# A change to a kernel

A Trainium2 kernel in Tile. Each change is traced through the code before it is run; then its result is given, and at the end why.

## The inputs

From the reference program:

~~~python
D_MODEL = 1024
BATCH = 1
SEQ = 256
DEPTH = 1
MEM_LEN = 256
SSM_WIDTH = 512
SSM_GROUP = 16
SSM_GROUPS = SSM_WIDTH // SSM_GROUP
SSM_STATE = 64
DSA_HEADS = 8
DSA_HEAD_DIM = 64
IDX_HEADS = 4
IDX_DIM = 64
IDX_TOPK_MAX = 256
Q_BLOCK = 128
MEM_HEADS = 4
MEM_HEAD_DIM = 128
N_BRANCHES = 3
ROPE_THETA = 10000.0
N_GROUPS = 4
EXPERTS_PER_GROUP = 8
N_EXPERTS = N_GROUPS * EXPERTS_PER_GROUP
TOP_K_EXPERTS = 2
EXPERT_FF = 512
EPS = 1e-6
IN_SPLITS = (SSM_WIDTH, DSA_HEADS * DSA_HEAD_DIM, DSA_HEAD_DIM, DSA_HEAD_DIM, IDX_HEADS * IDX_DIM, IDX_DIM, IDX_HEADS, MEM_HEADS * MEM_HEAD_DIM, N_BRANCHES * D_MODEL)
IN_COLS = sum(IN_SPLITS)
kernel_name = 'hybrid_s5_dsa_memxattn_hmoe'
F32 = jnp.float32
~~~

The reference program's inputs, by name, type and shape:

~~~text
x: float32 [1, 256, 1024]
mem: float32 [1, 256, 1024]
positions: int32 [1, 256]
g_mix: float32 [1, 1024]
g_mem: float32 [1, 1024]
w_in: float32 [1, 1024, 5060]
lam_re: float32 [1, 32, 64]
lam_im: float32 [1, 32, 64]
log_dt: float32 [1, 32]
b_re: float32 [1, 32, 64, 16]
b_im: float32 [1, 32, 64, 16]
c_re: float32 [1, 32, 16, 64]
c_im: float32 [1, 32, 16, 64]
d_skip: float32 [1, 512]
w_glu: float32 [1, 512, 512]
g_q: float32 [1, 64]
g_k: float32 [1, 64]
g_qm: float32 [1, 128]
g_km: float32 [1, 128]
w_mem_kv: float32 [1, 1024, 1024]
w_up_ssm: float32 [1, 512, 1024]
w_up_dsa: float32 [1, 512, 1024]
w_up_mem: float32 [1, 512, 1024]
w_out: float32 [1, 1024, 1024]
g_ffn: float32 [1, 1024]
w_group: float32 [1, 1024, 4]
b_group: float32 [1, 4]
w_expert: float32 [1, 1024, 32]
b_expert: float32 [1, 4, 8]
w_gate: float32 [1, 32, 1024, 512]
w_up: float32 [1, 32, 1024, 512]
w_down: float32 [1, 32, 512, 1024]
~~~

## The kernel

This version passes the check below. Parts that the changes do not touch are left out, as marked.

~~~python
from contextlib import ExitStack
import numpy as np
import concourse.bass as bass
import concourse.tile as tile
from concourse import mybir
from concourse._compat import with_exitstack
F32 = mybir.dt.float32
F32R = mybir.dt.float32r
BF16 = mybir.dt.bfloat16
I32 = mybir.dt.int32
I16 = mybir.dt.int16
U16 = mybir.dt.uint16
AF = mybir.ActivationFunctionType
ALU = mybir.AluOpType
AX = mybir.AxisListType
PSUM = bass.MemoryType.PSUM
D = 1024
T = 256
EPS = 1e-6
NE = 32
FF = 512
CAP = 32
TWO_PI = 6.283185307179586
PI_LO = 3.1415925
MAGIC = 12582912.0
# ... lines 26 to 28 left out
RSQRT_MAGIC = float(0x5F3759DF)
NEG = -3.0e38
MARK = -3.4e38
THR = -3.35e38
MS = 128.0 ** -0.5
SLOT = 2048
PAR = dict(ord=('qm', 'km', 'vm'), ra=1.0, rm=1.0, ring=(1, 2, 15, 23, 22), b=[2.6], pg=(3,), pm=4, ml=3, a0=8.0, s0=0.0, m0=5.0, warm=9, warm2=5, warm3=[3, 1])
NSLOT = 25
GEN = (1, 2, 3, 4, 5, 6, 10, 11, 12, 16, 18, 21)
FIXED = [s for s in range(NSLOT) if s not in GEN]
def _offsets(widths):
    off, o = {}, 0
    for k, w in widths.items():
        off[k] = (o, o + w)
        o += w
    return off, o
_EARLY = dict(halfpi=1, mask4=4, dskip=4, lre=16, lim=16, ldt=16, inv=32, iota=256, ident=128, gq=64,
              gk=64, gqm=128, gkm=128)
_LATE = dict(gffn=8, gff=8, bias=36, wr=288, tri=128, ones=128)
E_OFF, E_END = _offsets(_EARLY)
L_OFF, L_END = _offsets(_LATE)
MISC = 7 * 256 - E_END - 16
@with_exitstack
def hybrid_kernel(ctx: ExitStack, tc: tile.TileContext, A: dict, out: bass.AP, dbg=None):
    nc = tc.nc
    dbg = dbg or {}
    V, G, S, PE, SP = nc.vector, nc.gpsimd, nc.scalar, nc.tensor, nc.sync
    def dump(name, ap):
        if name in dbg:
            SP.dma_start(dbg[name], ap)
    def dump_sum(name, hi, lo):
        if name in dbg:
            t = sl(23, 0, 1024, b=4, t=T)
            V.tensor_tensor(t, hi, lo, ALU.add)
            SP.dma_start(dbg[name], t)
    pool = ctx.enter_context(tc.tile_pool(name="pool", bufs=1))
    arena = pool.tile([128, len(FIXED), SLOT], F32, name="arena")
    cur = {}
    def new(s, dt=F32):
        if s in GEN:
            cur[s] = pool.tile([128, SLOT], dt, tag=f"s{s}", name=f"s{s}")
    early = pool.tile([128, E_END], F32, name="early")
    g8 = pool.tile([128, 2, 8], F32, name="g8")
    misc = pool.tile([128, MISC], F32, name="misc")
    used = [0]
    def mi(*shape):
        n = int(np.prod(shape))
        v = misc[:, used[0]:used[0] + n]
        used[0] += n
        assert used[0] <= MISC, used[0]
        return v if len(shape) == 1 else v.rearrange("p (a b) -> p a b", a=shape[0])
    def sl(s, off, n, /, **dims):
        v = (cur[s] if s in GEN else arena[:, FIXED.index(s)])[:, off:off + n]
        if dims:
            names = list(dims)
            v = v.rearrange("p (" + " ".join(names) + ") -> p " + " ".join(names), **{k: dims[k] for k in names[:-1]})
        return v
    def ec(k):
        return early[:, E_OFF[k][0]:E_OFF[k][1]]
    ident, iota, halfpi = ec("ident"), ec("iota"), ec("halfpi")
    pp = ExitStack()
    PJ = pp.enter_context(tc.tile_pool(name="PJ", bufs=3, space=PSUM))
    MM = pp.enter_context(tc.tile_pool(name="MM", bufs=1, space=PSUM))
    AT = pp.enter_context(tc.tile_pool(name="AT", bufs=2, space=PSUM))
    SS = pp.enter_context(tc.tile_pool(name="SS", bufs=2, space=PSUM))
    def ss():
        return SS.tile([128, 512], F32, tag="ss", name="ss")
    def pj():
        return PJ.tile([128, 512], F32, tag="pj", name="pj")
    def mm():
        return MM.tile([128, 512], F32, tag="mm", name="mm")
    def at():
        return AT.tile([128, 512], F32, tag="at", name="at")
    x_tok = sl(0, 0, 2048, t=2, d=D)
    for s_ in (1, 2, 3, 4):
        new(s_, F32R)
    for s_ in (5, 6, 16, 18, 21):
        new(s_)
    hT = [sl(s, 0, 2048, k=8, t=T) for s in (1, 2)]
    mT = [sl(s, 0, 2048, k=8, t=T) for s in (3, 4)]
    xT_raw, mT_raw = sl(5, 0, 2048, k=8, t=T), sl(6, 0, 2048, k=8, t=T)
    RAW, SPL = (7, 8, 9), (10, 11, 12)
    places = {"gd": 5, "gm": 3, "gs": 4, "yd": 6, "ym": 16, "ys": 21, "ysp": 18}
    made = {}
    def gate(n):
        if "g" + n not in made:
            new(places["g" + n])
            made["g" + n] = sl(places["g" + n], 0, 2048, t=2, d=D)
        return made["g" + n]
    def pair_of(n):
        if n not in made:
            new(places[n], F32R)
            made[n] = [sl(places[n], 1024 * i, 1024, k=4, t=T) for i in range(2)]
        return made[n]
    toks = [sl(*at_, 1024, t=2, c=512) for at_ in ((0, 0), (0, 1024), (13, 1024))]
    qT, qiT = sl(14, 0, 1024, k=4, t=T), sl(14, 1024, 512, k=2, t=T)
    kbd = sl(14, 1536, 512)
    a_tok, kibd, sneg = sl(15, 0, 904, t=2, c=452), sl(15, 904, 512), sl(15, 1416, 512, t=2, s=T)
    kmT, qmT = sl(16, 0, 1024, k=4, t=T), sl(16, 1024, 1024, k=4, t=T)
    vm, uT = sl(17, 0, 1024, t=2, c=512), sl(17, 1024, 1024, k=4, t=T)
    lC, lAB = sl(18, 0, 1024).rearrange("p (g k h) -> p g k h", g=16, k=2), \
        sl(18, 1024, 1024).rearrange("p (q w s) -> p q w s", q=4, w=2)
    mem_tok = sl(5, 0, 2048, t=2, d=D)
    sms = [sl(22, 1024 * i, 1024, h=4, s=T) for i in range(2)]
    PTs = [sl(23, 1024 * i, 1024).rearrange("p (k h q) -> p k h q", k=2, h=4) for i in range(2)]
    caus, cneg = sl(24, 0, 512, t=2, s=T), sl(24, 512, 512, t=2, s=T)
    Zp = [sl(24, 1024 + 512 * i, 512).rearrange("p (g r h) -> p g r h", g=16, r=2) for i in range(2)]
    SP.dma_start(g8, A["g8"])
    SP.dma_start(xT_raw[:, 0:2], A["xT"][:, 0:2])
    warm = sl(24, 0, 512).bitcast(BF16)
    G.memset(warm, 0.0)
    S.activation(warm[:, 512:513], warm[:, 0:1], AF.Copy, scale=1.0)
    wps = at()
    for _ in range(PAR["warm"]):
        PE.matmul(wps, lhsT=warm[:, 0:128], rhs=warm[:, 0:512], start=True, stop=True)
# ... lines 144 to 146 left out
    def job(name, lhs, srcs, w, evac):
        j = dict(name=name, lhs=lhs, srcs=srcs, w=w, evac=evac, kts=4 * len(srcs), w2={}, ps=None, done=False)
        jobs.append(j)
        for i in range(2 * len(srcs)):
            if i % 2 == 0:
                halves_q.append((j, i // 2))
            quarters.append((j, i, len(halves_q) - 1))
        return j
    nload = [0]
    def load_half(n):
        while nload[0] <= n and nload[0] < len(halves_q):
            j, i = halves_q[nload[0]]
            dst = sl(RAW[nload[0] % 3], 0, 4 * j["w"], k=4, w=j["w"])
            if nload[0] == 0:
                for k in range(0, 4, 2):
                    SP.dma_start(dst[:, k:k + 2], j["srcs"][i][:, k:k + 2])
                    if k == 0:
                        SP.dma_start(xT_raw[:, 2:4], A["xT"][:, 2:4])
            else:
                SP.dma_start(dst, j["srcs"][i])
            nload[0] += 1
# ... lines 168 to 173 left out
        src = sl(RAW[hc % 3], 2 * w * (i % 2), 2 * w)
# ... lines 175 to 182 left out
        j, i, _ = quarters[q]
# ... lines 184 to 189 left out
        for k, tt in [(k, tt) for tt in range(2) for k in range(2)] if last else \
# ... lines 191 to 202 left out
    rx, rm, rxh = mi(2), mi(2), mi(2)
    def scaled(dst, r):
        def ev(tt, ps):
            S.activation(dst[:, tt, :], ps, AF.Copy, scale=r[:, tt:tt + 1])
        return ev
    def gated(n, nh):
        def ev(tt, ps):
            S.activation(gate(n)[:, tt, 512 * nh:512 * nh + 512], ps, AF.Tanh, scale=rxh[:, tt:tt + 1])
        return ev
    def halves(ap):
        return [ap[:, 0:4, :], ap[:, 4:8, :]]
    mg = sl(20, 0, 2048, t=2, d=D)
    mgT = []
    tg = sl(19, 0, 1024, t=2, c=512)
    def merge(n, nh, first):
        def ev(tt, ps):
            gt = gate(n)[:, tt, 512 * nh:512 * nh + 512]
            m = mg[:, tt, 512 * nh:512 * nh + 512]
            if first:
                V.scalar_tensor_tensor(m, gt, 1.0, ps, ALU.add, ALU.mult)
            else:
                V.scalar_tensor_tensor(gt, gt, 1.0, ps, ALU.add, ALU.mult)
                (V if n == "m" else G).tensor_tensor(m, m, gt, ALU.add)
        return ev
    def glu_ev(tt, ps):
        S.activation(tg[:, tt, :], ps, AF.Tanh, scale=0.5)
    def out_ev(nh):
        def ev(tt, ps):
            xs = x_tok[:, tt, 512 * nh:512 * nh + 512]
            V.scalar_tensor_tensor(xs, ps, 0.5, xs, ALU.mult, ALU.add)
        return ev
# ... lines 234 to 241 left out
    def gates(n, b):
        return [job("g" + n, hT, halves(A["w_g"][2 * b + nh]), 512, gated(n, nh)) for nh in range(2)]
    def ups(n, b):
        return [job(n, lambda: pair_of("y" + n), [A["w_upb"][b, nh]], 512, merge(n, nh, n == "d")) for nh in range(2)]
# ... lines 246 to 262 left out
    def load_memory():
        mem_there["done"] = True
        SP.dma_start(mT_raw, A["memT"])
        SP.dma_start(mem_tok, A["mem"].rearrange("(t p) d -> p t d", p=128))
    def split_T(dst, raw, g):
        for k in range(8):
            yield 0.4
            S.activation(dst[0][:, k], raw[:, k], AF.Copy, scale=g[:, k:k + 1])
            V.scalar_tensor_tensor(dst[1][:, k], raw[:, k], g[:, k:k + 1], dst[0][:, k], ALU.mult, ALU.subtract)
    junk = mi(64).bitcast(BF16)
    junk_x = sl(23, 1536, 512).bitcast(BF16)
    def sumsq(dst, src):
        for tt in range(2):
            S.activation(junk_x, src[:, tt, :], AF.Square, accum_out=dst[:, tt:tt + 1])
    newton = mi(3, 16)
    newton_n = [0]
    def inv_sqrt(v, n):
        w = v.shape[1]
        b = newton_n[0] % 2
        newton_n[0] += 1
        h, y, t = (newton[:, i, 8 * b:8 * b + w] for i in range(3))
        V.tensor_scalar(v, v, 1.0 / n, EPS, ALU.mult, ALU.add)
        V.tensor_scalar(y.bitcast(I32), v.bitcast(I32), -0.5, RSQRT_MAGIC, ALU.mult, ALU.add)
        V.tensor_scalar_mul(h, v, -0.5)
        for i in range(3):
            V.tensor_tensor(t, y, y, ALU.mult)
            V.tensor_tensor(t, t, h, ALU.mult)
            V.scalar_tensor_tensor(v if i == 2 else y, t, 1.5, y, ALU.add, ALU.mult)
    for n_, _ in enumerate(split_T(hT, xT_raw, g8[:, 0])):
        if n_ in (1, 3):
            split(n_ // 2)
    sumsq(rx, x_tok)
    inv_sqrt(rx, D)
    V.tensor_scalar_mul(rxh, rx, 0.5)
    def reduce_angle(a, k):
        V.tensor_scalar(k, a, 1.0 / TWO_PI, MAGIC, ALU.mult, ALU.add)
        V.tensor_scalar(k, k, MAGIC, None, ALU.subtract)
        for c in (CW1, CW2, CW3):
            V.scalar_tensor_tensor(a, k, -c, a, ALU.mult, ALU.add)
        V.tensor_scalar(a, a, PI_LO, -PI_LO, ALU.min, ALU.max)
# ... lines 303 to 314 left out
        S.activation(cth, thk, AF.Sin, scale=-1.0, bias=halfpi)
# ... lines 316 to 351 left out
    rope_t = {}
    for n_, nm in enumerate("qki"):
        rope_t[nm] = [sl(23, 768 + 256 * n_ + 128 * i, 128, t=2, c=64) for i in range(2)]
    def positions():
        V.tensor_copy(pc_f, posc)
        def parts(src, n, o):
            r = src.bitcast(U16).rearrange("p (n two) -> p n two", two=2)
            s = src.bitcast(I16).rearrange("p (n two) -> p n two", two=2)
            lo, hi = sl(13, o, n), sl(13, o + n, n)
            V.tensor_copy(lo, r[:, :, 0])
            V.tensor_copy(hi, s[:, :, 1])
            return lo, hi
        prl, prh = parts(posr, T, 0)
        pcl, pch = parts(posc, 2, 512)
        for tt in range(2):
            d1, d2 = sl(13, 1024, 256), sl(13, 1280, 256)
            G.tensor_scalar(d1, prh, pch[:, tt:tt + 1], 65536.0, ALU.subtract, ALU.mult)
            G.tensor_scalar(d2, prl, pcl[:, tt:tt + 1], None, ALU.subtract)
            G.tensor_tensor(d1, d1, d2, ALU.add)
            V.tensor_scalar(caus[:, tt, :], d1, 0.0, None, ALU.is_le)
            V.tensor_scalar(cneg[:, tt, :], caus[:, tt, :], 1.0, -NEG, ALU.subtract, ALU.mult)
        yield 2.0
        ang, angk, sin_t, cos_t = (sl(23, 64 * i, 64, t=2, c=32) for i in range(4))
        for tt in range(2):
            V.tensor_scalar_mul(ang[:, tt, :], ec("inv"), pc_f[:, tt:tt + 1])
        reduce_angle(ang, angk)
        S.activation(sin_t, ang, AF.Sin)
        S.activation(angk, ang, AF.Abs)
        S.activation(cos_t, angk, AF.Sin, scale=-1.0, bias=halfpi)
        yield 0.8
        for nm, g in (("i", None), ("k", ec("gk")), ("q", ec("gq"))):
            C, Sn = rope_t[nm]
            if g is None:
                V.tensor_copy(C[:, :, 0:32], cos_t)
                V.tensor_copy(C[:, :, 32:64], cos_t)
                V.tensor_scalar_mul(Sn[:, :, 0:32], sin_t, -1.0)
                V.tensor_copy(Sn[:, :, 32:64], sin_t)
            else:
                g1 = g[:, 0:32].unsqueeze(1).to_broadcast([128, 2, 32])
                g2 = g[:, 32:64].unsqueeze(1).to_broadcast([128, 2, 32])
                V.tensor_tensor(C[:, :, 0:32], cos_t, g1, ALU.mult)
                V.tensor_tensor(C[:, :, 32:64], cos_t, g2, ALU.mult)
                V.scalar_tensor_tensor(Sn[:, :, 0:32], sin_t, -1.0, g2, ALU.mult, ALU.mult)
                V.tensor_tensor(Sn[:, :, 32:64], sin_t, g1, ALU.mult)
        yield 1.0
    def rope(dst, src, tab, tt, nh, tmp):
        C, Sn = tab[0][:, tt, :], tab[1][:, tt, :]
        t = tmp.rearrange("p (h d) -> p h d", d=64)[:, :nh, :]
        Sb = [Sn[:, 32 * i:32 * i + 32].unsqueeze(1).to_broadcast([128, nh, 32]) for i in range(2)]
        V.tensor_tensor(t[:, :, 0:32], src[:, :, 32:64], Sb[0], ALU.mult)
        V.tensor_tensor(t[:, :, 32:64], src[:, :, 0:32], Sb[1], ALU.mult)
        V.tensor_tensor(dst, src, C.unsqueeze(1).to_broadcast([128, nh, 64]), ALU.mult)
        V.tensor_tensor(dst, dst, t, ALU.add)
    hst = mi(16)
    def head_rms(src, nh, dh, sq, st, gb=None):
        if sq is None:
            for h in range(nh):
                S.activation(junk[:, 0:dh], src[:, h, :], AF.Square, accum_out=st[:, h:h + 1])
        else:
            sq = sq.rearrange("p (h d) -> p h d", d=dh)[:, :nh, :]
            S.activation(sq, src, AF.Square)
            V.tensor_reduce(st, sq, AX.X, ALU.add)
        inv_sqrt(st, dh)
        V.tensor_tensor(src, src, st.unsqueeze(2).to_broadcast([128, nh, dh]), ALU.mult)
        if gb is not None:
            G.tensor_tensor(src, src, gb.unsqueeze(1).to_broadcast([128, nh, dh]), ALU.mult)
    def cols(tt):
        return slice(tt * 128, tt * 128 + 128)
    def transposed(src, n, ps=None):
        ps = at() if ps is None else ps
        for j in range(n):
            PE.transpose(ps[:, 128 * j:128 * j + 128], src[:, 128 * j:128 * j + 128], ident)
        return ps
# ... lines 425 to 428 left out
    def tables(hb):
        b = hbuf[hb % 2]
        m, k = b["v"]
        for j in range(2):
            g = 2 * hb + j
            G.tensor_scalar(k[:, j], iota, turn[:, g:g + 1], MAGIC, ALU.mult, ALU.add)
            G.tensor_scalar(m[:, j], iota, turn[:, g:g + 1], 0.0, ALU.mult, ALU.add)
        G.tensor_scalar(k, k, 1.0, -MAGIC, ALU.mult, ALU.add)
        G.tensor_tensor(m, m, k, ALU.subtract)
        S.activation(b["st"], m, AF.Sin, scale=6.283185)
        S.activation(b["ct"], m, AF.Abs)
        S.activation(b["ct"], b["ct"], AF.Sin, scale=-6.283185, bias=halfpi)
    def ssm():
        yield from ssm_params()
        tables(0)
        yield Ju
        for tt in range(2):
            ps = transposed(toks[0][:, tt, :], 4, ss())
            S.copy(uT[:, :, cols(tt)], ps.rearrange("p (b t) -> p b t", b=4))
        yield 0.1
        for hb in range(8):
            b = hbuf[hb % 2]
            blk, rp = hb // 2, hb % 2
            if rp == 0:
                ps = ss()
                for w in range(2):
                    PE.transpose(ps[:, 128 * w:128 * w + 128], Zp[w].rearrange("p g r h -> p (g r h)")[
                        :, 128 * blk:128 * blk + 128], ident)
                Zp_done["done"] = blk == 3
                for q in range(4):
                    S.activation(lAB[:, q].rearrange("p w s -> p (w s)"), ps[:, 0:256], AF.Copy,
                                 scale=ec("mask4")[:, q:q + 1])
                yield 0.1
            RE, IM = ss(), ss()
            for w, ps in ((0, RE), (1, IM)):
                for j in range(2):
                    PE.matmul(ps[:, 256 * j:256 * j + 256], lhsT=lAB[:, 2 * rp + j, w, :], rhs=uT[:, blk, :],
                              start=True, stop=True)
            RE, IM = (p.rearrange("p (j t) -> p j t", j=2) for p in (RE, IM))
            ct, st, v, z = b["ct"], b["st"], b["v"], b["z"]
            if hb < 7:
                tables(hb + 1)
            V.tensor_tensor(v[0], RE, ct, ALU.mult)
            V.tensor_tensor(z[0], IM, st, ALU.mult)
            G.tensor_tensor(v[0], v[0], z[0], ALU.add)
            yield 1.2
            V.tensor_tensor(v[1], IM, ct, ALU.mult)
            V.tensor_tensor(z[1], RE, st, ALU.mult)
            G.tensor_tensor(v[1], v[1], z[1], ALU.subtract)
            yield 1.2
            for w in range(2):
# ... lines 480 to 498 left out
            else:
                for o, src in ((0, yhalf), (64, yps[:, 0:T])):
                    r = slice(o, o + 64)
                    V.scalar_tensor_tensor(uT[r, blk, :], uT[r, blk, :], ec("dskip")[r, blk:blk + 1], src[r],
                                           ALU.mult, ALU.add)
                yield 0.7
        dump("yssm", uT)
        S.activation(uT, uT, AF.Gelu_apprx_tanh)
        hi, lo = pair_of("ysp")
        S.copy(hi, uT)
        V.tensor_tensor(lo, uT, hi, ALU.subtract)
        yield 1.2
        yield Jglu
        for tt in range(2):
            ps = transposed(tg[:, tt, :], 4, ss()).rearrange("p (b t) -> p b t", b=4)
            u = uT[:, :, cols(tt)]
            V.scalar_tensor_tensor(u, ps, 1.0, u, ALU.add, ALU.mult)
            hi, lo = (v[:, :, cols(tt)] for v in pair_of("ys"))
            S.activation(hi, u, AF.Copy, scale=0.5)
            V.scalar_tensor_tensor(lo, u, 0.5, hi, ALU.mult, ALU.subtract)
        dump_sum("ysT", *pair_of("ys"))
        yield 2.4
    mx, ssum = mi(16), mi(16)
    topk_done, mem_done, mem_normed, Zp_done = (dict(done=False) for _ in range(4))
    def softmax(sm, m, scale, s4):
        V.tensor_scalar_mul(m, m, -scale)
        for j in range(4):
            S.activation(sm[:, j, :], sm[:, j, :], AF.Exp, bias=m[:, j:j + 1], scale=scale, accum_out=s4[:, j:j + 1])
        V.reciprocal(s4, s4)
        for j in range(4):
            (G if j in PAR['pg'] else V).tensor_scalar_mul(sm[:, j, :], sm[:, j, :], s4[:, j:j + 1])
    def p_transposed(sm, PT, new_ps):
        for kt in range(2):
            ps = new_ps()
            for j in range(4):
                PE.transpose(ps[:, 128 * j:128 * j + 128], sm[:, j, kt * 128:kt * 128 + 128], ident)
            S.copy(PT[:, kt], ps.rearrange("p (b t) -> p b t", b=4))
    def y_split(n, h, c, ps):
        hi, lo = (v[:, h, c] for v in pair_of("y" + n))
        S.copy(hi, ps)
        V.tensor_tensor(lo, ps, hi, ALU.subtract)
    def attention():
        yield from positions()
        G.memset(kbd, 0.0)
        G.memset(kibd, 0.0)
        yield Ja
        for tt in range(2):
            c = cols(tt)
            qk = sl(22, 512 * tt, 512, h=8, d=64)
            tmp = sl(22, 1024, 512)
            rope(qk[:, 0:5, :], a_tok[:, tt, 128:448].rearrange("p (h d) -> p h d", h=5), rope_t["i"], tt, 5, tmp)
            G.tensor_copy(qk[:, 5, :], qk[:, 4, :])
            yield 1.6
            ksrc = a_tok[:, tt, 0:64].rearrange("p (h d) -> p h d", h=1)
            head_rms(ksrc, 1, 64, sl(22, 1536, 64), hst[:, 8 * tt:8 * tt + 1])
            rope(qk[:, 6:7, :], ksrc, rope_t["k"], tt, 1, tmp)
            G.tensor_copy(qk[:, 7, :], qk[:, 6, :])
            yield 1.0
            ps = transposed(sl(22, 512 * tt, 512), 4)
            V.tensor_copy(qiT[:, :, c], ps[:, 0:256].rearrange("p (b t) -> p b t", b=2))
            for o in range(2):
                h = slice(64 * o, 64 * o + 64)
                S.copy(kibd[h, 256 * o + 128 * tt:256 * o + 128 * tt + 128], ps[h, 256:384])
                S.copy(kbd[h, 256 * o + 128 * tt:256 * o + 128 * tt + 128], ps[h, 384:512])
            yield 0.4
        iscs = []
        for tt in range(2):
            r = sms[tt]
            for hp in range(2):
                ps = at()
                PE.matmul(ps, lhsT=qiT[:, hp, cols(tt)], rhs=kibd, start=True, stop=True)
                S.activation(r[:, 2 * hp:2 * hp + 2, :].rearrange("p h s -> p (h s)"), ps, AF.Relu)
            wi = hst[:, 8 * tt:8 * tt + 4]
            V.tensor_scalar_mul(wi, a_tok[:, tt, 448:452], 0.0625)
            isc = sl(13, 256 * tt, 256)
            V.tensor_scalar_mul(isc, r[:, 0, :], wi[:, 0:1])
# ... lines 575 to 581 left out
        for tt in range(2):
# ... lines 583 to 587 left out
            V.scalar_tensor_tensor(isc, isc, THR, caus[:, tt, :], ALU.is_le, ALU.mult)
            V.tensor_scalar(sneg[:, tt, :], isc, 1.0, -NEG, ALU.subtract, ALU.mult)
            yield 0.5
        dump("sneg", sneg)
        topk_done["done"] = True
        yield Jq
        for tt in range(2):
            src = toks[1][:, tt, :].rearrange("p (h d) -> p h d", h=8)
            head_rms(src, 8, 64, sl(22, 512 * tt, 512), hst[:, 8 * tt:8 * tt + 8])
            yield 1.5
            qr = sl(22, 512 * tt, 512, h=8, d=64)
            rope(qr, src, rope_t["q"], tt, 8, sl(22, 1024 + 512 * tt, 512))
            yield 1.9
            ps = transposed(sl(22, 512 * tt, 512), 4)
            S.copy(qT[:, :, cols(tt)], ps.rearrange("p (b t) -> p b t", b=4))
            yield 0.1
        dump("qT", qT)
        v_tok = a_tok[:, :, 64:128]
        def scores(tt, h4):
            sm, m = sms[h4], mx[:, 8 + 4 * h4:12 + 4 * h4]
            for i in range(2):
                ps = at()
                PE.matmul(ps, lhsT=qT[:, 2 * h4 + i, cols(tt)], rhs=kbd, start=True, stop=True)
                for o in range(2):
                    V.tensor_tensor_reduce(sm[:, 2 * i + o, :], ps[:, 256 * o:256 * o + 256], sneg[:, tt, :], 1.0,
                                           MARK, ALU.add, ALU.max, m[:, 2 * i + o:2 * i + o + 1])
                yield 0.7
            softmax(sm, m, 0.125, ssum[:, 8 * tt + 4 * h4:8 * tt + 4 * h4 + 4])
            yield 1.2
        def values(tt, h4):
            PT = PTs[h4]
            p_transposed(sms[h4], PT, at)
            yield 0.1
            ps = at().rearrange("p (h t) -> p h t", h=4)[:, 0:2]
            for i in range(2):
                for o in range(2):
                    for kt in range(2):
                        PE.matmul(ps[64 * o:64 * o + 64, i, :], lhsT=v_tok[:, kt, :], rhs=PT[:, kt, 2 * i + o, :],
                                  start=kt == 0, stop=kt == 1)
            yield mem_done
            y_split("d", slice(2 * h4, 2 * h4 + 2), cols(tt), ps)
            yield 0.4
        its = [(tt, h4) for tt in range(2) for h4 in range(2)]
        yield from scores(*its[0])
        for n in range(4):
            if n < 3:
                yield from scores(*its[n + 1])
            yield from values(*its[n])
        dump_sum("ydT", *pair_of("yd"))
    hst_m, mx_m, ss_m = mi(16), mi(8), mi(8)
    def memory():
        sumsq(rm, mem_tok)
        inv_sqrt(rm, D)
        yield from split_T(mT, mT_raw, g8[:, 1])
        for J, tok, dst, g in ((Jkm, toks[0], kmT, "gkm"), (Jqm, toks[2], qmT, "gqm")):
            yield J
            for tt in range(2):
                head_rms(tok[:, tt, :].rearrange("p (h d) -> p h d", h=4), 4, 128, None, hst_m[:, 8 * tt:8 * tt + 4], ec(g))
                yield 1.0
                ps = transposed(tok[:, tt, :], 4, mm())
                S.copy(dst[:, :, cols(tt)], ps.rearrange("p (b t) -> p b t", b=4))
                yield 0.1
        mem_normed["done"] = True
        yield Jvm
        PT = sl(6, 0, 2048).rearrange("p (k h q) -> p k h q", k=2, h=4)
        for tt in range(2):
            sm, m = sl(5, 1024 * tt, 1024, h=4, s=T), mx_m[:, 4 * tt:4 * tt + 4]
            for h2 in range(2):
                ps = mm()
                for i in range(2):
                    PE.matmul(ps[:, 256 * i:256 * i + 256], lhsT=qmT[:, 2 * h2 + i, cols(tt)], rhs=kmT[:, 2 * h2 + i, :],
                              start=True, stop=True)
                pv = ps.rearrange("p (h s) -> p h s", h=2)
                V.tensor_reduce(m[:, 2 * h2:2 * h2 + 2], pv, AX.X, ALU.max)
                S.copy(sm[:, 2 * h2:2 * h2 + 2, :], pv)
                yield 0.6
            softmax(sm, m, MS, ss_m[:, 4 * tt:4 * tt + 4])
            yield 1.2
            p_transposed(sm, PT[:, :, :, cols(tt)], mm)
            yield 0.1
        for h2 in range(2):
            ps = mm().rearrange("p (h t) -> p h t", h=2)
            for i in range(2):
                h = 2 * h2 + i
                for kt in range(2):
                    PE.matmul(ps[:, i, :], lhsT=vm[:, kt, 128 * h:128 * h + 128], rhs=PT[:, kt, h, :], start=kt == 0,
                              stop=kt == 1)
            y_split("m", slice(2 * h2, 2 * h2 + 2), slice(0, T), ps)
            yield 0.6
        dump_sum("ymT", *pair_of("ym"))
        mem_done["done"] = True
    def merged_T(nh):
        if not mgT:
            for s_ in (5, 6):
                new(s_, F32R)
                mgT.append(sl(s_, 0, 2048, k=8, t=T))
        for tt in range(2):
            ps = transposed(mg[:, tt, 512 * nh:512 * nh + 512], 4, ss()).rearrange("p (b t) -> p b t", b=4)
            o = [mgT[n][:, 4 * nh:4 * nh + 4, cols(tt)] for n in range(2)]
            S.copy(o[0], ps)
            V.tensor_tensor(o[1], ps, o[0], ALU.subtract)
    gens = [[attention(), PAR['a0'], None, PAR['ra']], [ssm(), PAR['s0'], None, 1.0], [memory(), PAR['m0'], mem_there, PAR['rm']]]
    def advance(budget):
# ... lines 691 to 706 left out
    def drain(gen_done):
        while any(g[0] is gen_done for g in gens):
            n = len(gens)
            advance(0.1)
            if len(gens) == n and all(g[2] is not None and not g[2]["done"] for g in gens):
                return
    nq = len(quarters)
    RING = (13, 24) + PAR['ring'] + (18, 19, 21, 4, 3, RAW[nq // 2 % 3], 20, RAW[(nq // 2 + 1) % 3],
            RAW[(nq // 2 + 2) % 3]) + tuple(SPL[(nq + i) % 3] for i in range(3)) + (5, 6, 16)
    def chunks(src, by_columns=False):
        g, u = (src(n).rearrange("(p k) f -> p k f", k=8) for n in ("w_gate", "w_up"))
        d = src("w_down").rearrange("(h b p) d -> p h b d", h=2, b=2)
        dc = src("w_down").rearrange("(f p) d -> p f d", p=128)
        return [v[:, 4 * i:4 * i + 4, :] for i in range(2) for v in (g, u)] + \
            ([dc[:, :, 512 * i:512 * i + 512] for i in range(2)] if by_columns else [d[:, i] for i in range(2)])
# ... lines 722 to 724 left out
    def place(n):
        s = RING[n % len(RING)]
        new(s)
        chunk_at[n] = sl(s, 0, SLOT)
        return chunk_at[n]
    def feed(upto):
        while fed[0] < min(upto, len(allc)):
            c = allc[fed[0]]
            dst = place(fed[0]).rearrange("p (k w) -> p k w", k=c.shape[1])
            SP.dma_start(dst, c)
            fed[0] += 1
    late = sl(14, 0, L_END)
    def lc(k):
        return late[:, L_OFF[k][0]:L_OFF[k][1]]
    att, stt, mmt = (g[0] for g in gens)
    x_back = [False]
    def finish(gen):
        while True:
            g = next((g for g in gens if g[0] is gen), None)
            if g is None or (g[2] is not None and not g[2]["done"]):
                return
            try:
                r = next(gen)
            except StopIteration:
                gens.remove(g)
                return
            g[2] = r if isinstance(r, dict) else None
    x2T = []
    def x2_T(nh):
        if not x2T:
            new(16)
            x2T.append(sl(16, 0, 2048, k=8, t=T))
        for tt in range(2):
            ps = transposed(x_tok[:, tt, 512 * nh:512 * nh + 512], 4, at()).rearrange("p (b t) -> p b t", b=4)
            (S.copy if tt else V.tensor_copy)(x2T[0][:, 4 * nh:4 * nh + 4, cols(tt)], ps)
    ssq4 = mi(4)
    def x2_half(nh):
        x2_T(nh)
        for tt in range(2):
            S.activation(sl(17, 0, 512), x_tok[:, tt, 512 * nh:512 * nh + 512], AF.Square,
                         accum_out=ssq4[:, 2 * nh + tt:2 * nh + tt + 1])
    def logits(nh):
        for tt in range(2):
            for kt in range(4 * nh, 4 * nh + 4):
                PE.matmul(lps[tt], lhsT=x2T[0][:, kt, cols(tt)], rhs=wr[:, kt, :], start=kt == 0, stop=kt == 7)
    wr = lc("wr").rearrange("p (k w) -> p k w", k=8)
    tri, ones = (lc(n_).bitcast(BF16)[:, 0:128] for n_ in ("tri", "ones"))
    def router_loads():
        SP.dma_start(x_tok, A["x"].rearrange("(t p) d -> p t d", p=128))
        SP.dma_start(late, A["late"])
        for n_, v in (("tri", tri), ("ones", ones)):
            t_ = sl(14, 1216, 128)
            G.tensor_copy(t_, lc(n_))
            G.tensor_copy(v, t_)
        G.tensor_tensor(wr, wr, lc("gffn").unsqueeze(2).to_broadcast([128, 8, 36]), ALU.mult)
    for q in range(len(quarters)):
        j, i, _ = quarters[q]
        if j is Jkm and i == 0:
            finish(mmt)
# ... lines 784 to 799 left out
        if j is Jo[1] and i == 1:
            x2_half(0)
        if j is Jo[1] and i == 2:
            lps = [ss()[:, 0:36] for _ in range(2)]
            logits(0)
            S.activation(newton[:, 0, 0:1], ssq4[:, 1:2], AF.Sqrt)
        if mem_normed["done"] and topk_done["done"]:
            free.add(13)
        if Zp_done["done"] and topk_done["done"]:
            free.add(24)
        if all(g[0] is not att for g in gens):
            if 15 not in free:
                router_loads()
            free.update((15, 22, 23))
        if all(g[0] is not stt for g in gens):
            free.update((18, 19))
# ... lines 816 to 822 left out
        for before, n in ((7, 13), (5, 15), (3, 17), (2, 18), (1, 19)):
# ... lines 824 to 828 left out
    def rt(*shape):
        n = 2 * int(np.prod(shape, initial=1))
        v = sl(14, rto[0], n)
        rto[0] += n
        assert rto[0] <= 1152
        if not shape:
            return v
        names = ["t", "a", "b"][:1 + len(shape)]
        return v.rearrange("p (" + " ".join(names) + ") -> p " + " ".join(names), t=2,
                           **({"a": shape[0]} if len(shape) > 1 else {}))
# ... lines 839 to 848 left out
    for tt in range(2):
        V.scalar_tensor_tensor(lgp[:, tt, 0:4], lps[tt][:, 0:4], r2[:, tt:tt + 1], lc("bias")[:, 0:4], ALU.mult, ALU.add)
        V.scalar_tensor_tensor(elr[:, tt], lps[tt][:, 4:36], r2[:, tt:tt + 1], lc("bias")[:, 4:36], ALU.mult, ALU.add)
    def b_(t, n):
        return t.unsqueeze(2).to_broadcast([128, t.shape[1], n])
    wps = at()
    for _ in range(PAR["warm2"]):
# ... lines 856 to 860 left out
    for tt in range(2):
        V.match_replace(out=mk[:, tt, :], in_to_replace=lst[:, tt, :], in_values=lgp[:, tt, :], imm_value=MARK)
    V.tensor_scalar(pen, mk[:, :, 0:4], THR, -1.0e30, ALU.is_gt, ALU.mult)
    V.tensor_tensor(el, el, pen.unsqueeze(3).to_broadcast([128, 2, 4, 8]), ALU.add)
    for tt in range(2):
        V.max(out=top[:, tt, :], in_=elr[:, tt, :])
    V.tensor_copy(lst2[:, :, 0:2], top[:, :, 0:2])
    for tt in range(2):
        V.match_replace(out=mke[:, tt, :], in_to_replace=lst2[:, tt, :], in_values=elr[:, tt, :], imm_value=MARK)
# ... lines 870 to 892 left out
    both = sl(14, 1184, 16).bitcast(BF16)
    V.tensor_tensor(both, asg[:, 0, :], asg[:, 1, :], ALU.add)
    cps = at()[0:1, 0:32]
    PE.matmul(cps, lhsT=ones[:, 0:1], rhs=both, start=True, stop=True)
# ... lines 897 to 903 left out
    ACC = ctx.enter_context(tc.tile_pool(name="ACC", bufs=1, space=PSUM))
    W4 = ctx.enter_context(tc.tile_pool(name="W4", bufs=4, space=PSUM))
    acc = [[ACC.tile([128, 512], F32, tag=f"acc{tt}{nh}", name=f"acc{tt}{nh}") for nh in range(2)] for tt in range(2)]
    gff = mi(8)
    V.tensor_copy(gff, lc("gff"))
    def w4():
        return W4.tile([128, 512], F32, tag="w4", name="w4")
# ... lines 911 to 913 left out
    SH = [yhalf, early[:, E_OFF["gq"][0]:E_OFF["gq"][0] + 256]]
    def one_hot(dst, col, fac):
        for tt in range(2):
            G.tensor_scalar(dst[:, tt, :], iota[:, 0:CAP], col[:, tt:tt + 1], fac[:, tt:tt + 1], ALU.is_equal, ALU.mult)
    def turned(n):
        ps = w4()[:, 0:256].rearrange("p (t q) -> p t q", t=2)
        for tt in range(2):
            PE.transpose(ps[:, tt, :], Cf[:, tt, :], ident)
        CT = sl(14, 256 * n, 256, t=2, q=128)
        V.tensor_copy(CT, ps)
        return CT
    def combine(CT, y, n, nh, start=False, stop=False):
        for tt in range(2):
            PE.matmul(acc[tt][nh], lhsT=CT[0:n, tt, :], rhs=y[0:n], start=start, stop=stop)
    def group(n, e0, weights, done, first=False, last=False, extra=False):
        b = n % 2
        wts = {}
        def weights_of(j):
            if j not in wts:
                wts[j] = weights(j)
            return wts[j]
        def dispatch(half):
            xg = w4().rearrange("p (k s) -> p k s", k=4)
            for k in range(4):
                for tt in range(2):
                    PE.matmul(xg[:, k, :], lhsT=x_tok[:, tt, 4 * half + k::8], rhs=Df[:, tt, :], start=tt == 0,
                              stop=tt == 1)
            for k in range(0, 4, 2):
                h = slice(4 * half + k, 4 * half + k + 2)
                V.tensor_tensor(xe[:, h], xg[:, k:k + 2], b_(gff[:, h], 128), ALU.mult)
        def gate_up(j, gu, half):
            wt = weights_of(j)
            for kt in range(4 * half, 4 * half + 4):
                for q in range(4):
                    w = wt[2 * (kt // 4) + q // 2].rearrange("p (k w) -> p k w", k=4)
                    PE.matmul(gu[32 * q:32 * q + 32, :], lhsT=xe[:, kt, 32 * j:32 * j + 32],
                              rhs=w[:, kt % 4, 256 * (q % 2):256 * (q % 2) + 256], start=kt == 0, stop=kt == 7,
                              tile_position=(0, 32 * q))
            done(j, 2 * half + 2)
# ... lines 953 to 964 left out
        CT = turned(b)
        if last:
            V.tensor_copy(Cm[:, :, 0:3], Cm[:, :, 3:4].to_broadcast([128, 2, 3, CAP]))
            CTL = turned(1 - b)
# ... lines 969 to 1030 left out
        for nh in range(2):
# ... lines 1032 to 1038 left out
    def late_weights(e0, j):
        ws = []
        for i, c in enumerate(chunks(lambda n: A[n][bass.ds(e0 + j, 1)].rearrange("o a b -> (o a) b"))):
            s_ = SPARE[i]
            new(s_)
            ws.append(sl(s_, 0, SLOT))
            SP.dma_start(ws[-1].rearrange("p (k w) -> p k w", k=c.shape[1]), c)
        return ws
    for g in range(8):
        if g == 7:
            SPARE = [RING[n % len(RING)] for n in range(len(allc) - len(RING), len(allc) - len(RING) + 7)]
# ... lines 1050 to 1067 left out
    def rows8(m):
        return np.ascontiguousarray(m.reshape(128, 8, -1))
    def tiles(m):
        return np.ascontiguousarray(m.reshape(-1, 128, m.shape[1]).transpose(1, 0, 2))
    def rep(v):
        return np.broadcast_to(v.reshape(1, -1), (128, v.size))
    def pairs(m):
        m = m.reshape(16, 2, *m.shape[1:])
        return np.moveaxis(m, 0, 2).reshape(128, 16, *m.shape[3:])
# ... lines 1077 to 1087 left out
        "wr": tiles(np.concatenate([i["w_group"][0], i["w_expert"][0]], 1)).reshape(128, -1),
# ... lines 1089 to 1109 left out
def kernel(**inputs):
    import concourse.bacc as bacc
    from concourse.bass_utils import run_bass_kernel_spmd
    arrays = layout(**inputs)
    nc = bacc.Bacc("TRN2", target_bir_lowering=False, num_devices=1)
    aps = {n: nc.dram_tensor(n, a.shape, mybir.dt.from_np(a.dtype), kind="ExternalInput").ap()
           for n, a in arrays.items()}
    out = nc.dram_tensor("out_0_dram", (T, D), F32, kind="ExternalOutput").ap()
    with tile.TileContext(nc, schedule_with_timeline_sim=True) as tc:
        hybrid_kernel(tc, aps, out)
    r = run_bass_kernel_spmd(nc, [arrays], core_ids=[0])
    return np.asarray(r.results[0]["out_0_dram"]).reshape(1, T, D)
~~~

## The check

Each version is built for the chip and then run in the instruction-level simulator with its race detector on. The run must end, and the outputs must be finite and agree with the reference within bounds. A version can fail by a data race, a semaphore race, a deadlock, NaN or inf, wrong values, a read of memory that it has not written, or a refusal by the build. The simulator fills memory that was never written with NaN and refuses most reads of bytes that still belong to an earlier tile. Tile gives a tile its slot at its first write; tiles of one tag take their slots in the order in which the code first writes them, while other ready work may be reordered; a deadlock over slots is found when the kernel is built. The race detector takes semaphore waits and drains, with what follows from them, as order. Queue order serves between TensorE's matmuls and transposes, except in the row-tile case below; on another engine it does not order a compute instruction's write after an earlier compute instruction's read, whatever the distance. It also counts as data races, when nothing orders them, two engines on one PSUM bank and 32-partition quadrant, reads included; two matmuls from different row tiles of one tiling mode into one bank and quadrant; and two Pool instructions in which different Q7 cores both read or both write the same 16 partitions, the cores being counted from each operand's start partition. A wait on an engine's compute instruction covers its earlier compute instructions. Most reads of SBUF or PSUM bytes last written under another tensor's name are refused, padding included.

## Change 1, to the kernel above

~~~diff
--- before.py
+++ after.py
@@ -34,7 +34,7 @@
 SLOT = 2048
 PAR = dict(ord=('qm', 'km', 'vm'), ra=1.0, rm=1.0, ring=(1, 2, 15, 23, 22), b=[2.6], pg=(3,), pm=4, ml=3, a0=8.0, s0=0.0, m0=5.0, warm=9, warm2=5, warm3=[3, 1])
 NSLOT = 25
-GEN = (1, 2, 3, 4, 5, 6, 10, 11, 12, 16, 18, 21)
+GEN = (1, 2, 3, 4, 5, 6, 10, 11, 12, 14, 16, 18, 21)
 FIXED = [s for s in range(NSLOT) if s not in GEN]
 def _offsets(widths):
     off, o = {}, 0
@@ -100,7 +100,7 @@
     def at():
         return AT.tile([128, 512], F32, tag="at", name="at")
     x_tok = sl(0, 0, 2048, t=2, d=D)
-    for s_ in (1, 2, 3, 4):
+    for s_ in (1, 2, 3, 4, 14):
         new(s_, F32R)
     for s_ in (5, 6, 16, 18, 21):
         new(s_)
@@ -121,13 +121,14 @@
             made[n] = [sl(places[n], 1024 * i, 1024, k=4, t=T) for i in range(2)]
         return made[n]
     toks = [sl(*at_, 1024, t=2, c=512) for at_ in ((0, 0), (0, 1024), (13, 1024))]
-    qT, qiT = sl(14, 0, 1024, k=4, t=T), sl(14, 1024, 512, k=2, t=T)
-    kbd = sl(14, 1536, 512)
-    a_tok, kibd, sneg = sl(15, 0, 904, t=2, c=452), sl(15, 904, 512), sl(15, 1416, 512, t=2, s=T)
+    qi2, q2 = sl(14, 0, 1024, h=4, t=T), sl(14, 0, 1024, h=8, t=128)
+    kk = sl(14, 1024, 1024).rearrange("p (w n t) -> p w n t", w=2, n=2)
+    a_tok, sneg = sl(15, 0, 904, t=2, c=452), sl(15, 1416, 512, t=2, s=T)
+    qr = [sl(22, 0, 512), sl(15, 904, 512)]
     kmT, qmT = sl(16, 0, 1024, k=4, t=T), sl(16, 1024, 1024, k=4, t=T)
     vm, uT = sl(17, 0, 1024, t=2, c=512), sl(17, 1024, 1024, k=4, t=T)
     lC, lAB = sl(18, 0, 1024).rearrange("p (g k h) -> p g k h", g=16, k=2), \
-        sl(18, 1024, 1024).rearrange("p (q w s) -> p q w s", q=4, w=2)
+        sl(18, 1024, 256, w=2, s=128)
     mem_tok = sl(5, 0, 2048, t=2, d=D)
     sms = [sl(22, 1024 * i, 1024, h=4, s=T) for i in range(2)]
     PTs = [sl(23, 1024 * i, 1024).rearrange("p (k h q) -> p k h q", k=2, h=4) for i in range(2)]
@@ -274,13 +275,13 @@
     def sumsq(dst, src):
         for tt in range(2):
             S.activation(junk_x, src[:, tt, :], AF.Square, accum_out=dst[:, tt:tt + 1])
-    newton = mi(3, 16)
+    newton = mi(3, 32)
     newton_n = [0]
     def inv_sqrt(v, n):
         w = v.shape[1]
         b = newton_n[0] % 2
         newton_n[0] += 1
-        h, y, t = (newton[:, i, 8 * b:8 * b + w] for i in range(3))
+        h, y, t = (newton[:, i, 16 * b:16 * b + w] for i in range(3))
         V.tensor_scalar(v, v, 1.0 / n, EPS, ALU.mult, ALU.add)
         V.tensor_scalar(y.bitcast(I32), v.bitcast(I32), -0.5, RSQRT_MAGIC, ALU.mult, ALU.add)
         V.tensor_scalar_mul(h, v, -0.5)
@@ -455,15 +456,14 @@
                     PE.transpose(ps[:, 128 * w:128 * w + 128], Zp[w].rearrange("p g r h -> p (g r h)")[
                         :, 128 * blk:128 * blk + 128], ident)
                 Zp_done["done"] = blk == 3
-                for q in range(4):
-                    S.activation(lAB[:, q].rearrange("p w s -> p (w s)"), ps[:, 0:256], AF.Copy,
-                                 scale=ec("mask4")[:, q:q + 1])
+                S.copy(lAB.rearrange("p w s -> p (w s)"), ps[:, 0:256])
                 yield 0.1
             RE, IM = ss(), ss()
-            for w, ps in ((0, RE), (1, IM)):
-                for j in range(2):
-                    PE.matmul(ps[:, 256 * j:256 * j + 256], lhsT=lAB[:, 2 * rp + j, w, :], rhs=uT[:, blk, :],
-                              start=True, stop=True)
+            for i in range(2):
+                for w, ps in ((0, RE), (1, IM)):
+                    o = 64 * rp + 32 * (i ^ w)
+                    PE.matmul(ps[:, 256 * (i ^ w):256 * (i ^ w) + 256], lhsT=lAB[o:o + 32, w, :], rhs=uT[o:o + 32, blk, :],
+                              start=True, stop=True, tile_position=(o, 0))
             RE, IM = (p.rearrange("p (j t) -> p j t", j=2) for p in (RE, IM))
             ct, st, v, z = b["ct"], b["st"], b["v"], b["z"]
             if hb < 7:
@@ -537,11 +537,21 @@
         hi, lo = (v[:, h, c] for v in pair_of("y" + n))
         S.copy(hi, ps)
         V.tensor_tensor(lo, ps, hi, ALU.subtract)
+    def parts_of(dst, ps):
+        ps = ps.rearrange("p (b t) -> p b t", t=128)
+        for o in range(2):
+            r, r_ = (slice(64 * n, 64 * n + 64) for n in (o, 1 - o))
+            S.copy(dst[r, o::2], ps[r])
+            V.tensor_tensor(dst[r_, o::2], ps[r], dst[r, o::2], ALU.subtract)
+    def products_of(ps, q, w):
+        for i in range(2):
+            for n in range(2):
+                PE.matmul(ps[:, 256 * i:256 * i + 256], lhsT=q[:, i, :], rhs=kk[:, w, n, :], start=n == 0, stop=n == 1)
     def attention():
         yield from positions()
-        G.memset(kbd, 0.0)
-        G.memset(kibd, 0.0)
         yield Ja
+        head_rms(a_tok[:, :, 0:64], 2, 64, sl(22, 1536, 128), hst[:, 0:2])
+        yield 1.5
         for tt in range(2):
             c = cols(tt)
             qk = sl(22, 512 * tt, 512, h=8, d=64)
@@ -549,24 +559,20 @@
             rope(qk[:, 0:5, :], a_tok[:, tt, 128:448].rearrange("p (h d) -> p h d", h=5), rope_t["i"], tt, 5, tmp)
             G.tensor_copy(qk[:, 5, :], qk[:, 4, :])
             yield 1.6
-            ksrc = a_tok[:, tt, 0:64].rearrange("p (h d) -> p h d", h=1)
-            head_rms(ksrc, 1, 64, sl(22, 1536, 64), hst[:, 8 * tt:8 * tt + 1])
-            rope(qk[:, 6:7, :], ksrc, rope_t["k"], tt, 1, tmp)
+            rope(qk[:, 6:7, :], a_tok[:, tt, 0:64].rearrange("p (h d) -> p h d", h=1), rope_t["k"], tt, 1, tmp)
             G.tensor_copy(qk[:, 7, :], qk[:, 6, :])
             yield 1.0
             ps = transposed(sl(22, 512 * tt, 512), 4)
-            V.tensor_copy(qiT[:, :, c], ps[:, 0:256].rearrange("p (b t) -> p b t", b=2))
-            for o in range(2):
-                h = slice(64 * o, 64 * o + 64)
-                S.copy(kibd[h, 256 * o + 128 * tt:256 * o + 128 * tt + 128], ps[h, 256:384])
-                S.copy(kbd[h, 256 * o + 128 * tt:256 * o + 128 * tt + 128], ps[h, 384:512])
+            parts_of(qi2[:, :, c], ps[:, 0:256])
+            S.copy(kk[:, :, 0, c], ps[:, 256:512].rearrange("p (w t) -> p w t", w=2))
+            V.tensor_tensor(kk[:, :, 1, c], ps[:, 256:512].rearrange("p (w t) -> p w t", w=2), kk[:, :, 0, c], ALU.subtract)
             yield 0.4
         iscs = []
         for tt in range(2):
             r = sms[tt]
             for hp in range(2):
                 ps = at()
-                PE.matmul(ps, lhsT=qiT[:, hp, cols(tt)], rhs=kibd, start=True, stop=True)
+                products_of(ps, qi2[:, 2 * hp:2 * hp + 2, cols(tt)], 0)
                 S.activation(r[:, 2 * hp:2 * hp + 2, :].rearrange("p h s -> p (h s)"), ps, AF.Relu)
             wi = hst[:, 8 * tt:8 * tt + 4]
             V.tensor_scalar_mul(wi, a_tok[:, tt, 448:452], 0.0625)
@@ -591,23 +597,23 @@
         dump("sneg", sneg)
         topk_done["done"] = True
         yield Jq
+        head_rms(toks[1].rearrange("p t (h d) -> p (t h) d", h=8), 16, 64, sl(22, 0, 1024), hst)
+        yield 3.0
         for tt in range(2):
             src = toks[1][:, tt, :].rearrange("p (h d) -> p h d", h=8)
-            head_rms(src, 8, 64, sl(22, 512 * tt, 512), hst[:, 8 * tt:8 * tt + 8])
-            yield 1.5
-            qr = sl(22, 512 * tt, 512, h=8, d=64)
-            rope(qr, src, rope_t["q"], tt, 8, sl(22, 1024 + 512 * tt, 512))
+            rope(qr[tt].rearrange("p (h d) -> p h d", h=8), src, rope_t["q"], tt, 8, sl(22, 1024 + 512 * tt, 512))
             yield 1.9
-            ps = transposed(sl(22, 512 * tt, 512), 4)
-            S.copy(qT[:, :, cols(tt)], ps.rearrange("p (b t) -> p b t", b=4))
+        def queries(tt):
+            ps = transposed(qr[tt], 4)
             yield 0.1
-        dump("qT", qT)
+            parts_of(q2, ps)
+            yield 1.4
         v_tok = a_tok[:, :, 64:128]
         def scores(tt, h4):
             sm, m = sms[h4], mx[:, 8 + 4 * h4:12 + 4 * h4]
             for i in range(2):
                 ps = at()
-                PE.matmul(ps, lhsT=qT[:, 2 * h4 + i, cols(tt)], rhs=kbd, start=True, stop=True)
+                products_of(ps, q2[:, 4 * h4 + 2 * i:4 * h4 + 2 * i + 2, :], 1)
                 for o in range(2):
                     V.tensor_tensor_reduce(sm[:, 2 * i + o, :], ps[:, 256 * o:256 * o + 256], sneg[:, tt, :], 1.0,
                                            MARK, ALU.add, ALU.max, m[:, 2 * i + o:2 * i + o + 1])
@@ -628,22 +634,25 @@
             y_split("d", slice(2 * h4, 2 * h4 + 2), cols(tt), ps)
             yield 0.4
         its = [(tt, h4) for tt in range(2) for h4 in range(2)]
+        yield from queries(0)
         yield from scores(*its[0])
         for n in range(4):
+            if n == 1:
+                yield from queries(1)
             if n < 3:
                 yield from scores(*its[n + 1])
             yield from values(*its[n])
         dump_sum("ydT", *pair_of("yd"))
-    hst_m, mx_m, ss_m = mi(16), mi(8), mi(8)
+    hst_m, mx_m, ss_m = mi(8), mi(8), mi(8)
     def memory():
         sumsq(rm, mem_tok)
         inv_sqrt(rm, D)
         yield from split_T(mT, mT_raw, g8[:, 1])
         for J, tok, dst, g in ((Jkm, toks[0], kmT, "gkm"), (Jqm, toks[2], qmT, "gqm")):
             yield J
+            head_rms(tok.rearrange("p t (h d) -> p (t h) d", h=4), 8, 128, None, hst_m, ec(g))
+            yield 1.8
             for tt in range(2):
-                head_rms(tok[:, tt, :].rearrange("p (h d) -> p h d", h=4), 4, 128, None, hst_m[:, 8 * tt:8 * tt + 4], ec(g))
-                yield 1.0
                 ps = transposed(tok[:, tt, :], 4, mm())
                 S.copy(dst[:, :, cols(tt)], ps.rearrange("p (b t) -> p b t", b=4))
                 yield 0.1
@@ -733,9 +742,8 @@
             dst = place(fed[0]).rearrange("p (k w) -> p k w", k=c.shape[1])
             SP.dma_start(dst, c)
             fed[0] += 1
-    late = sl(14, 0, L_END)
     def lc(k):
-        return late[:, L_OFF[k][0]:L_OFF[k][1]]
+        return sl(14, 0, L_END)[:, L_OFF[k][0]:L_OFF[k][1]]
     att, stt, mmt = (g[0] for g in gens)
     x_back = [False]
     def finish(gen):
@@ -767,16 +775,18 @@
         for tt in range(2):
             for kt in range(4 * nh, 4 * nh + 4):
                 PE.matmul(lps[tt], lhsT=x2T[0][:, kt, cols(tt)], rhs=wr[:, kt, :], start=kt == 0, stop=kt == 7)
-    wr = lc("wr").rearrange("p (k w) -> p k w", k=8)
-    tri, ones = (lc(n_).bitcast(BF16)[:, 0:128] for n_ in ("tri", "ones"))
     def router_loads():
         SP.dma_start(x_tok, A["x"].rearrange("(t p) d -> p t d", p=128))
-        SP.dma_start(late, A["late"])
+        new(14)
+        SP.dma_start(sl(14, 0, L_END), A["late"])
+        wr = lc("wr").rearrange("p (k w) -> p k w", k=8)
+        tri, ones = (lc(n_).bitcast(BF16)[:, 0:128] for n_ in ("tri", "ones"))
         for n_, v in (("tri", tri), ("ones", ones)):
             t_ = sl(14, 1216, 128)
             G.tensor_copy(t_, lc(n_))
             G.tensor_copy(v, t_)
         G.tensor_tensor(wr, wr, lc("gffn").unsqueeze(2).to_broadcast([128, 8, 36]), ALU.mult)
+        return wr, tri, ones
     for q in range(len(quarters)):
         j, i, _ = quarters[q]
         if j is Jkm and i == 0:
@@ -809,7 +819,7 @@
             free.add(24)
         if all(g[0] is not att for g in gens):
             if 15 not in free:
-                router_loads()
+                wr, tri, ones = router_loads()
             free.update((15, 22, 23))
         if all(g[0] is not stt for g in gens):
             free.update((18, 19))
~~~

### Trace

1. Hunks in order.
- `GEN` gains 14, and `new(14, F32R)` makes slot 14 a tagged tile "s14".
- `qT`, `qiT`, `kbd`, `kibd` go. New are `qi2`/`q2` (s14, 0..1023), `kk` (s14, 1024..2047) and `qr` (slot 22 0..511, slot 15 904..1415). `lAB` shrinks to [128,2,128].
- `newton` becomes 3×32, with halves of 16 columns.
- `ssm`: one `S.copy` replaces four masked copies. The RE/IM matmuls become K=32 row tiles with `tile_position=(o, 0)`, in PSUM tag "ss".
- `parts_of` and `products_of` are added, and the two memsets are removed.
- `head_rms` moves out of the `tt` loops, for 2, 16 and 8 heads. `hst_m` shrinks to 8.
- `queries(tt)` fills `q2` just before the scores. PSUM tag "at".
- `router_loads` calls `new(14)` and returns `wr, tri, ones`.

2. Space. The arena loses one 8 KiB slot and tag s14 adds one, so SBUF is unchanged. `misc` grows by 48 columns for `newton` and shrinks by 8 for `hst_m`. E_END = 1+4+4+16+16+16+32+256+128+64+64+128+128 = 857, so MISC = 1792−857−16 = 919. The printed `mi` calls add to 6+64+96+16+32+24+4+8 = 250. Other `mi` calls lie in left-out lines, so the total cannot be formed.

3. `inv_sqrt` widths. The widest call is now 16 (`hst` whole), and `newton[:, i, 16*b:16*b+w]` gives columns 0..15 or 16..31, inside 32. The `sq` views hold 128 = 2×64 and 1024 = 16×64 elements. `toks[1]` is 1024 contiguous columns, so `(t h)` merges with stride 64. In `memory`, 8 heads fill the 8 columns of `hst_m`. All shapes agree.

4. `ssm` values. The old matmul took a K=128 `lAB` masked by `mask4[:, q]`, q = 2·rp+j. The new one reads rows o = 64·rp+32·j with j = i^w, and writes columns 256·j. This equals the old product if `mask4` selects quadrant q; its layout is left out. `lhsT` and `rhs` both start at partition o, which matches the tile position.

5. `ssm` banks. For hb=0 (rp=0) the issue order is: (i0,w0) RE, row 0, columns 0..255; (i0,w1) IM, row 32, columns 256..511; (i1,w0) RE, row 32, columns 256..511; (i1,w1) IM, row 0, columns 0..255. For hb=7 (rp=1) the rows are 64, 96, 96, 64. Each output has M=128 and covers all four quadrants. RE is one [128,512] fp32 tile, one bank, and it receives matmul 1 from row tile 0 and matmul 3 from row tile 32. IM receives matmul 2 from row 32 and matmul 4 from row 0.

6. Does anything order matmuls 1 and 3? The Trainium skill, PSUM — Partial Sum Buffer, states that different row tiles cannot use one bank at once, that software must synchronise them, and that such writes raise the collision error. Under the check, queue order does not serve across row tiles. Under Tile two TensorE writes get queue order only, so each row tile needs its own PSUM tile. The four matmuls share their inputs: `lAB` from one `S.copy` and `uT[:, blk, :]`. Any semaphore wait on those therefore falls before matmul 1.

7. Can the `i ^ w` order supply a chain? Matmul 2 and matmul 3 share row 32, and matmuls 1 and 4 share row 0. Matmul 1 (row 0) to matmul 2 (row 32) crosses row tiles, so no chain leads from 1 to 3. For IM, 2→3 is ordered, but 3→4 crosses row tiles again, so 2→4 is open as well. Matmul 3 needs no slot wait, because RE got its slot at matmul 1. For hb=0 matmul 2 may wait for the other "ss" slot, last held by the `tt=1` transposes and read by the `S.copy` into `uT`. That wait is on ScalarE work that does not follow matmul 1. No drain or wait on matmul 1 stands between them, so this is an unordered pair on one bank and quadrant on every trip.

8. `parts_of` values. For o=0, `dst[0:64, 0::2]` takes the rounded part of `ps[0:64]` and `dst[64:128, 0::2]` the remainder. For o=1 the halves swap. Each head column then holds hi over lo, or lo over hi. `qk[:, 5]` and `qk[:, 7]` duplicate the keys, so `kk[:, w, n]` has the key on both partition halves. `products_of` sums (hi+lo)·khi and (hi+lo)·klo. Each group of two closes (`stop=n == 1`) before the next `start`, which clears bits only, so columns 0..255 keep their data.

9. `parts_of` legality. The `tensor_tensor` has one PSUM input and one SBUF input, both starting at partition r, and its output starts at 64 or 0. The rule on differing start quadrants concerns two SBUF inputs, which is not the case here. `S.copy` and the VectorE read share `ps`, a single tile, and the VectorE op depends on the copy through `dst[r, o::2]`. Writes of float32r from both engines and float32r matmul operands match the declared tile dtype. Whether the builder restricts 64-partition shifted writes, the Trainium skill does not say.

10. Written before read. `qi2` gets all 128 partitions, 4 heads and both `tt`. `kk` gets w, n ∈ {0,1} and both `tt`, 1024 columns. The removed memsets zeroed block-diagonal padding that no longer exists. `q2` overlays `qi2` in the same tile after the index matmuls, and Tile tracks that overwrite.

11. `qr` lifetimes. `queries(0)` transposes `qr[0]` (slot 22, 0..511) before `scores(0,0)` overwrites `sms[0]`. `qr[1]` lies in slot 15, clear of `sms` and between `a_tok` (ends at 904) and `sneg` (starts at 1416). The order is scores(0,0), scores(0,1), values, `queries(1)`, scores(1,0), so both `tt=0` scores are traced before `q2` is rewritten. Tag "at" has two slots; the `ps` of `queries` is read before the next two allocations.

12. Second s14 tile. `router_loads` runs only after `att` has finished, so all readers of the first tile precede the DMA. That DMA writes 0..595 (L_END = 8+8+36+288+128+128 = 596). `t_` at 1216 is written before it is read. `logits` reads `wr` from the enclosing scope, bound at the call. Several uses of `rt` views are in left-out lines and are not judged.

13. Weighing. Steps 8 to 12 close on printed lines, with an `mi` overflow or a builder refusal of the row-tiled or float32r operands as possibilities that no printed line establishes. Steps 5 to 7 show two row tiles writing each of RE and IM with no wait, on every schedule, first at hb=0. The forecast is a PSUM bank conflict reported as a data race.

Verdict before the run: it fails with a data race (chance of passing: 14 in 100).

### Result

The version failed with a data race.

~~~text
PsumBankConflict: PSUM bank conflict (core 0): PE WRITE(ss_299) and the earlier PE WRITE(ss_299) both use PSUM bank 7, partitions 0-31, and nothing orders them: the earlier instruction is PE instruction #103 and engine PE is only synchronized with PE instructions through #102. PSUM collision: two Tensor Engine matmuls from different row tiles (stationary operands at SBUF partitions 0 and 32, tiling mode 32x128) write the same PSUM bank quadrant (partitions 0-127 and 0-127) without ordering. The PE array runs different row tiles of one tiling mode concurrently; on trn2 this is NRT error 1004 (PSUM_COLLISION) at 4 or more fp32 columns per matmul and silently wrong sums at 1-2 columns.
Prior Instruction I-301 :  PE Matmult wait:S[Activation_49]>=36 out=[dt.float32@ss_299_set:[[512, 128], [1, 256]]] in=[dt.float32@arena_58_set+13312:[[24576, 32], [1, 256]], dt.float32@s18_82_set+1024:[[2048, 32], [1, 128]]] start_tensor_calc=True stop_tensor_calc=True tile_size=(32, 128) tile_position=(0, 0) 
Current Instruction I-303 :  PE Matmult out=[dt.float32@ss_299_set+256:[[512, 128], [1, 256]]] in=[dt.float32@arena_58_set+799744:[[24576, 32], [1, 256]], dt.float32@s18_82_set+66560:[[2048, 32], [1, 128]]] start_tensor_calc=True stop_tensor_calc=True tile_size=(32, 128) tile_position=(32, 0)  update:S[PE_49]+=3
~~~

## Trying a fix

Steps 5 to 7 found this: I-301 and I-303 are matmuls 1 and 3, from row tiles 0 and 32, both writing `ss_299` in bank 7. A repair must give each row tile its own PSUM tile. Sorting products by row tile supplies that and keeps `tile_position`.

~~~diff
--- before.py
+++ after.py
@@ -459,20 +459,22 @@
                 S.copy(lAB.rearrange("p w s -> p (w s)"), ps[:, 0:256])
                 yield 0.1
-            RE, IM = ss(), ss()
-            for i in range(2):
-                for w, ps in ((0, RE), (1, IM)):
-                    o = 64 * rp + 32 * (i ^ w)
-                    PE.matmul(ps[:, 256 * (i ^ w):256 * (i ^ w) + 256], lhsT=lAB[o:o + 32, w, :], rhs=uT[o:o + 32, blk, :],
+            rows = [ss(), ss()]
+            for w in range(2):
+                for i in range(2):
+                    o = 64 * rp + 32 * i
+                    PE.matmul(rows[i][:, 256 * w:256 * w + 256], lhsT=lAB[o:o + 32, w, :], rhs=uT[o:o + 32, blk, :],
                               start=True, stop=True, tile_position=(o, 0))
-            RE, IM = (p.rearrange("p (j t) -> p j t", j=2) for p in (RE, IM))
+            RE, IM = ([p[:, 256 * w:256 * w + 256] for p in rows] for w in range(2))
             ct, st, v, z = b["ct"], b["st"], b["v"], b["z"]
             if hb < 7:
                 tables(hb + 1)
-            V.tensor_tensor(v[0], RE, ct, ALU.mult)
-            V.tensor_tensor(z[0], IM, st, ALU.mult)
+            for i in range(2):
+                V.tensor_tensor(v[0][:, i], RE[i], ct[:, i], ALU.mult)
+                V.tensor_tensor(z[0][:, i], IM[i], st[:, i], ALU.mult)
             G.tensor_tensor(v[0], v[0], z[0], ALU.add)
             yield 1.2
-            V.tensor_tensor(v[1], IM, ct, ALU.mult)
-            V.tensor_tensor(z[1], RE, st, ALU.mult)
+            for i in range(2):
+                V.tensor_tensor(v[1][:, i], IM[i], ct[:, i], ALU.mult)
+                V.tensor_tensor(z[1][:, i], RE[i], st[:, i], ALU.mult)
             G.tensor_tensor(v[1], v[1], z[1], ALU.subtract)
             yield 1.2
~~~

Each "ss" tile now receives both of its matmuls from one row tile, where queue order serves; a later trip waits for the VectorE reads before it reuses the slot. The products still take two tiles per trip and the pool keeps `bufs=2`, so the bank count stands. The risks are a left-out line that likely does not use `RE` or `IM` as whole views, and a value or race fault hidden in the attention changes. Passing is the likelier end. Chance of passing: 80 in 100.

The patched version passed the check.

The pass confirms that two "ss" tiles, each written from one row tile, close the race, and that no second fault the check sees lay behind it; the patched version was not run on a chip. It cures the fault and keeps the row tiles. It gives up whole-tile VectorE products: eight per trip instead of four. "must give each row tile its own PSUM tile" is too strong, since a wait would also serve. The forecast's guess about left-out lines held.

## Why change 1 failed

The Trainium skill, PSUM — Partial Sum Buffer, decides the case: different row tiles may not write one bank and quadrant at the same time unless software orders them, even at disjoint columns. Before the change both halves came from 128-row matmuls, where queue order serves.

A chip is exposed too: the same page reports error 1004 at four or more fp32 columns, and these matmuls write 256. This kernel on a chip: not run.

The trace in hindsight. Steps 5 to 7 decided it. One sentence of step 6 is too strong: what has to be separate, or ordered, is the bank and quadrant. A PSUM tile for each row tile is one way to get there, and the one the patched version takes.

Step 7's "last held by the `tt=1` transposes" was a guess; if the two slots alternate, `IM` likely follows the `Zp` transposes. Step 4 rested on the left-out `mask4` layout, and steps 2 and 12 on left-out lines; the patched version passed with all of them as they stood.

The second pair, matmuls 2 and 4 into `IM`, is not reported; the same patch removes it. The build accepted the `mi` total, the row tiles, the float32r operands and the shifted writes of `parts_of`, and the patched version keeps them all.

To carry over. When a change splits a 128-row matmul into row tiles with `tile_position`, list for each 2 KiB PSUM bank which row positions write it. Two positions of one tiling mode on one bank and quadrant need a wait or an explicit drain between them, or separate banks or quadrants; disjoint columns and an interleaved issue order give neither.
